# A change to a kernel

A Trainium2 kernel in raw Bass. Each change is traced through the code before it is run; then its result is given, and at the end why.

## The inputs

From the reference program:

~~~python
D_MODEL = 1024
BATCH = 1
SEQ = 256
DEPTH = 1
PLE_DIM = 256
D_FF = 2816
N_HEADS = 8
N_KV_HEADS = 2
HEAD_DIM = 64
HEADS_PER_GROUP = N_HEADS // N_KV_HEADS
NSA_WIDTH = N_HEADS * HEAD_DIM
KV_WIDTH = N_KV_HEADS * HEAD_DIM
S5_WIDTH = D_MODEL - NSA_WIDTH
S5_GROUP = 16
S5_GROUPS = S5_WIDTH // S5_GROUP
S5_STATE = 64
CMP_LEN = 32
CMP_STRIDE = 16
CMP_HIDDEN = 256
SEL_BLOCK = 64
SEL_TOPK = 16
WINDOW = 512
Q_BLOCK = 128
ROPE_THETA = 10000.0
RMS_EPS = 1e-6
NEG = -1e30
BIG = 1e9
IN_COLS = NSA_WIDTH + 6 * KV_WIDTH + 3 * N_HEADS + S5_WIDTH
DEPTH_2 = 2
CTX_LEN = 256
GRID_W = 64
N_BRANCH = 3
BRANCH_W = D_MODEL // 2
RET_HEADS = 4
RET_DK = BRANCH_W // RET_HEADS
DIFF_HEADS = 4
DIFF_DV = BRANCH_W // DIFF_HEADS
DIFF_DQK = DIFF_DV // 2
MLP_GROUPS = 4
MLP_GW = BRANCH_W // MLP_GROUPS
CHUNK = 128
RET_CHUNK = 128
ROPE_BASE = 10000.0
EPS = 1e-6
KV_SIZES = (BRANCH_W, BRANCH_W, BRANCH_W, BRANCH_W)
REST_SIZES = (BRANCH_W,) * 7 + (N_BRANCH * D_MODEL,)
def setup_inputs(seed=0):
    out = dict(first_inputs(seed))
    for name, value in second_inputs(seed + 1).items():
        if name != "x":
            out[name + "_2"] = value
    return out
def setup_inputs(seed=0):
    import zlib
    import numpy as np
    out = dict(_drawn_inputs(seed))
    spreads = {}
    factors = {'norm_mix': 3.14,
     'cmp_pe_k': 8.0,
     'cmp_pe_v': 2.784,
     's5_a_re': 8.0,
     's5_a_im': 2.718,
     's5_log_dt': 2.754,
     's5_b_re': 3.87,
     's5_b_im': 3.838,
     's5_c_re': 3.842,
     's5_c_im': 3.794,
     's5_b_glu': 8.0,
     'norm_ffn2': 2.827,
     'norm_ple': 6.127,
     'g_post_2': 2.675,
     'diff_lambda_q_2': 4.123,
     'diff_lambda_k_2': 8.0}
    for name, (base, spread) in spreads.items():
        noise = np.random.default_rng([zlib.crc32(name.encode()), seed]).standard_normal(out[name].shape)
        drawn = base * np.exp(spread * noise) if base else spread * noise
        out[name] = jnp.asarray(drawn.astype(out[name].dtype))
    for name, factor in factors.items():
        out[name] = (out[name] * factor).astype(out[name].dtype)
    return out
~~~

## The kernel

This version passes the check below. Parts that the changes do not touch are left out, as marked.

~~~python
from contextlib import ExitStack
import numpy as np
import concourse.bass as bass
from concourse import mybir
ACT = mybir.ActivationFunctionType
ALU = mybir.AluOpType
AX_X = mybir.AxisListType.X
F32 = mybir.dt.float32
F32R = mybir.dt.float32r
I32 = mybir.dt.int32
BF16 = mybir.dt.bfloat16
P = 128
AREA = 25472
D = 1024
KT = D // P
T = 256
# ... lines 17 to 22 left out
HEADS, HD = 8, 64
# ... lines 24 to 26 left out
CH = 4
NC = T // CH
# ... lines 29 to 52 left out
def stream_plan():
# ... lines 54 to 60 left out
    names.extend([("u", j) for j in range(4)] + [("kc",), ("vc",)])
# ... lines 62 to 67 left out
    names.extend([("plew", c) for c in range(2)] + [("pleg", j) for j in range(KT)])
# ... lines 69 to 77 left out
SPLIT_KINDS = ("ffn1", "ffn2", "u", "kc", "vc", "q", "ks", "kw", "vg", "pleg", "dk", "dq", "dv", "dg",
               "rk", "rq", "rv", "rg", "mv", "mu", "mg", "mlog", "wbo", "wo", "wout")
UNIT_WIDTH = lambda name: BW if name[0] == "wbo" and name[3] == 1 else UW
SPLIT_UNITS = [name for name in UNITS if name[0] in SPLIT_KINDS]
SPLIT = {name: n for n, name in enumerate(SPLIT_UNITS)}
FU = 3 * FT
LOW = {}
for _name in SPLIT_UNITS:
    _who = "pool" if _name[0] in ("wout", "pleg") else "dve"
    LOW[_name] = (_who, 1 + sum(1 for w, _ in LOW.values() if w == _who))
PACK = [
    ("g_ffn1", 8), ("g_mix", 8), ("g_ffn2", 8), ("g_ple", 8), ("g_final", 8), ("g_pre", 16), ("g_post", 16),
    ("b_mod", 48), ("pT", 512), ("ident", 128), ("ones", 128), ("rot64", 128), ("steps", 256),
]
PACK1 = [
    ("a_re", 16), ("a_im", 16), ("log_dt", 16), ("s5_d", 4), ("b_glu", 4), ("b_re", 512),
    ("b_im", 512), ("c_re", 512), ("c_im", 512), ("pe", 32), ("w2k", 128), ("w2v", 128),
    ("cos1", 256), ("sin1", 256), ("causal", 128), ("cmask", 32), ("cneg", 32), ("gmask", 2),
]
PACK2 = [
    ("lamq", 256), ("lamk", 256), ("ret_logit", 16), ("wsT", 1024), ("rot128", 128),
    ("cosr", 256), ("sinr", 256), ("cosd", 256), ("sind", 256), ("dist", 512), ("jrow", 4),
]
width = lambda parts: sum(n for _, n in parts)
OFF = {}
for _parts, _base in ((PACK, 0), (PACK1, width(PACK)), (PACK2, width(PACK))):
    for _k, (_name, _n) in enumerate(_parts):
# ... lines 105 to 111 stand in the diff
    + [(("cmpk",), "act"), (("cmpv",), "act"), (("s5y", 3), "dve"), (("turn",), "act"), (("kcmp",), "act"), (("vcmp",), "dve")]
    + [(("glu", j), "act") for j in range(4)]
    + [(("cscore",), "dve"), (("cprob",), "act")]
)
BANK_USES += [(None, None)] * (-len(BANK_USES) % 4)
BANK_USES += [(("wout", j), "dve") for j in range(KT)]
BANK_USES += [(("plew", _j), "act") for _j in range(4)] + [(("pleg", _j), "act") for _j in range(KT)]
for _l in range(LAYERS):
    for _n, _part in enumerate(HEAD_PARTS[_l] + SLOT_PARTS[_l]):
        _tiles, _who = (4 if _l == 0 else 2, "dve") if _part == "mv" else (4, "act")
        for _j in range(4):
            if _j < _tiles:
                BANK_USES += [((_part, _l, _j), _who)]
            _rope = RING_ROPES[_l].get(4 * (_n - len(HEAD_PARTS[_l])) + _j)
            if _rope:
                BANK_USES += [(("rope", _rope, _l, half), "dve") for half in range(2)]
    for _f in range(KT):
        BANK_USES += [(("mlog", _l, _b, _f), "act") for _b in range(3)]
        BANK_USES += [(("wbo", _l, _b, _f), "dve") for _b in range(3)]
    BANK_USES += [(("wo", _l, j), "act") for j in range(KT)]
    if _l == 0:
        BANK_USES += [(("woc", _l, j), "act") for j in range(LATE_HALF, KT)]
BANK = {}
_taken = {"act": 0, "dve": 0}
for _n, (_name, _eng) in enumerate(BANK_USES):
# ... lines 137 to 139 left out
    BANK[_name] = (_n % 4, _n, _eng, _taken[_eng])
NORMED = [0, 8, 16, 24]
# ... lines 142 to 168 left out
def two_block_kernel(nc, stream, mod_stream, cond, pack, pack2, bs_rows, x_in, ctx_in, out):
    with ExitStack() as es:
# ... lines 171 to 210 left out
        area = sb("area", [P, AREA])
# ... lines 212 to 241 left out
        cpow = cut(NST, 2, CH * 32)
        uT = cut(4, CH, NC)
        flat_u = area[:, Area.at - T * 4:Area.at]
        scan_decay = cut(NST, NC)
        lag = cut(CH - 1, 4, P)
        s5v = cut(24, NST)
        at_bT = Area.at
        bT = cut(CH, 2, 4 * P)
# ... lines 250 to 262 left out
        pwp = area[:, at_tables:at_tables + KT * T].rearrange("p (a b) -> p a b", a=KT)
# ... lines 264 to 304 left out
        def bank(b, a=0, n=512):
            return ps[:, 512 * b + a:512 * b + a + n]
# ... lines 307 to 312 left out
        units_multiplied = sem("units_multiplied")
        act_evac = sem("act_evac")
# ... lines 315 to 322 left out
        normed_ready = sem("normed_ready")
# ... lines 324 to 330 left out
        S = {}
        def s(name):
            if name not in S:
                S[name] = sem(name)
            return S[name]
        EV = {"act": act_evac, "dve": dve_evac}
        def wait_taken(eng, name):
            _, _, who, count = BANK[name]
            eng.wait_ge(EV[who], count)
# ... lines 340 to 392 left out
        def _(pe):
            def unit(name, rounds=0):
# ... lines 395 to 408 left out
            all_p, all_t = slice(0, P), slice(0, T)
            def sumsq(n, tokens=T, at=0, b=7, tiles=range(KT)):
                for k in tiles:
                    pe.wait_ge(squares_ready, KT * n + k + 1)
                    src = (sq if n < 6 else sq2)[:, k, at:at + tokens]
                    m = pe.matmul(bank(b, 0, tokens), c("ones"), src, start=(k == 0), stop=(k == KT - 1), skip_group_check=True)
                    if k == KT - 1:
                        m.then_inc(sumsq_ready, 1)
            def ffn(tag, n_norm, n_ffn):
                sumsq(n_norm, T)
                def first_up():
                    wts = [split_unit((tag, w, 0)) for w in ("w1", "w3")]
                    for k in range(KT):
                        pe.wait_ge(normed_ready, NORMED[n_norm] + k + 1)
                        for half in range(2):
                            m = exact(bank(4, T * half, T), wts[half], (all_p, slice(P * k, P * k + P)),
                                      hn, (all_p, k, slice(0, T)), k == 0 and half == 0, k == KT - 1)
                            if k == KT - 1:
                                m.then_inc(units_multiplied, 1)
                def up(f, body=0):
                    for half, w in enumerate(("w1", "w3")):
                        wt = split_unit((tag, w, f), body)
                        for k in range(KT):
                            m = exact(bank(4 + f % 4, T * half, T), wt, (all_p, slice(P * k, P * k + P)),
                                      hn, (all_p, k, slice(0, T)), k == 0 and half == 0, k == KT - 1)
                        m.then_inc(units_multiplied, 1)
                def down(f, body=0, hidden=0):
                    wt = split_unit((tag, "w2", f), body)
                    pe.wait_ge(hidden_ready, FT * n_ffn + f + 1 + hidden)
                    for j in range(KT):
                        m = exact(bank(j // 2, T * (j % 2), T), wt, (all_p, slice(P * j, P * j + P)),
# ... lines 440 to 449 left out
            pe.wait_ge(consts_loaded, 16 * NC_DMAS)
            ffn("ffn1", 0, 0)
            sumsq(1, T)
            def project_pair(names, tokens, sem_, counts):
                wts = [split_unit(name) for name in names]
                for name in names:
                    bank_free(pe, name)
                for k in range(KT):
                    pe.wait_ge(sem_, counts[k])
                    for name, wt in zip(names, wts):
                        m = exact(bank(BANK[name][0], 0, tokens), wt, (all_p, slice(P * k, P * k + P)),
                                  hn, (all_p, k, slice(0, tokens)), k == 0, k == KT - 1)
                        if k == KT - 1:
                            m.then_inc(units_multiplied, 1)
            def project(name, tokens=T, cols=None, kt=KT, src=None):
                split = name in SPLIT
                wt = split_unit(name) if split else unit(name)
                bank_free(pe, name)
                b = BANK[name][0]
                for k in range(kt):
                    if split:
                        m = exact(bank(b, 0, tokens), wt, (all_p, slice(P * k, P * k + P)), hn, (all_p, k, slice(0, tokens)),
                                  k == 0, k == kt - 1)
                    else:
# ... lines 474 to 480 stand in the diff
                if k >= 2:
                    pe.wait_ge(s("bt_copied"), k - 1)
                for part in range(2):
                    for j in range(4):
                        m = pe.transpose(bank(4 + 2 * (k % 2) + part, P * j, P), bpow[k][:, part, P * j:P * j + P], c("ident"))
                m.then_inc(s("bt_turned"), 1)
            def lags():
                bank_free(pe, ("lags",))
                b = BANK["lags",][0]
                for j in range(4):
                    for part in range(2):
                        for r in range(4):
                            i = 4 * j + r
                            m = pe.matmul(ps[32 * r:32 * r + 32, 512 * b + 96 * j:512 * b + 96 * j + 96],
                                          bpow[0][:, part, 32 * i:32 * i + 32], cpow[:, i, part, 0:96],
                                          start=(part == 0), stop=(part == 1), skip_group_check=True)
                m.then_inc(s("lags_made"), 1)
            def s5_in(j):
                if j == 0:
                    pe.wait_ge(s("bt_copied"), 4)
                else:
                    pe.wait_ge(s("s5_prod"), j)
                wait_taken(pe, ("u", j))
                for part in range(2):
                    for q in range(CH):
                        for r in range(4):
                            rows = slice(32 * r, 32 * r + 32)
                            o = bank(4 + r, NC * part, NC)
                            w = bT[rows, q, part, P * j:P * j + P]
                            if q == 0:
                                m = pe.matmul(o, w, uT[rows, j, 0, :], start=True, stop=False, skip_group_check=True)
                            else:
                                m = pe.matmul(o[:, 1:NC], w, uT[rows, j, CH - q, 0:NC - 1], start=False, stop=(q == CH - 1),
                                              skip_group_check=True)
                m.then_inc(s("s5_bu"), 1)
            def s5_out(j):
                bank_free(pe, ("s5y", j))
                if j == 0:
                    wait_taken(pe, ("lags",))
# ... lines 520 to 522 left out
                for t in range(CH):
                    for part in range(2):
                        for r in range(4):
                            pe.matmul(ps[32 * r:32 * r + 32, 512 * b + NC * t:512 * b + NC * t + NC],
                                      cpow[:, 4 * j + r, part, 32 * t:32 * t + 32], x[:, part, r, :],
                                      start=(t == 0 and part == 0), stop=(t == 0 and part == 1), skip_group_check=True)
                for t in range(1, CH):
                    for q in range(1, t + 1):
                        m = pe.matmul(bank(b, NC * t, NC), lag[:, t - q, j, :], uT[:, j, q, :], start=False, stop=(q == t),
                                      skip_group_check=True)
                m.then_inc(s("s5_y"), 1)
            rotations = [[6], [0, 1], [2, 3], [4, 5]]
            turned_tiles = [("kc",), ("q", 1), ("q", 3), ("kw",)]
            def rotate(n):
                bank_free(pe, ("rot", n))
                wait_taken(pe, turned_tiles[n])
                for h_, z in enumerate(rotations[n]):
                    m = pe.matmul(bank(BANK["rot", n][0], T * h_, T), c("rot64"), zq[:, z, :], start=(h_ == 0), stop=True,
                                  skip_group_check=True)
                m.then_inc(s("rotated"), 1)
            def project_gates(cc_):
                wt = split_unit(("vg", cc_))
                for tt in range(2):
                    if cc_ == 0:
                        bank_free(pe, ("vg", tt))
                    for k in range(3 * cc_, min(3 * cc_ + 3, KT)):
                        m = exact(bank(BANK["vg", tt][0], 0, 280), wt, (all_p, slice(280 * (k - 3 * cc_), 280 * (k - 3 * cc_) + 280)),
# ... lines 550 to 555 stand in the diff
            turn_input(2)
# ... lines 557 to 563 stand in the diff
            project(("q", 1))
            project(("q", 2))
            rotate(1)
            project(("q", 3))
            project(("ks",))
            s5_out(0)
            s5_in(1)
            project(("kw",))
            rotate(2)
            project_gates(0)
            rotate(3)
            project_gates(1)
            s5_out(1)
            s5_in(2)
            project_gates(2)
            s5_out(2)
            s5_in(3)
            for cc_ in range(4):
                wts = [unit((tag, cc_)) for tag in ("cmpk", "cmpv")]
                if cc_ == 0:
                    pe.wait_ge(s("blk_ready"), 2)
                    for tag in ("cmpk", "cmpv"):
                        bank_free(pe, (tag,))
                for lp in range(4 * cc_, 4 * cc_ + 4):
                    for kv, tag in enumerate(("cmpk", "cmpv")):
# ... lines 589 to 594 left out
            def scores(p):
# ... lines 596 to 603 left out
                rows = [slice(HD * g, HD * g + HD) for g in range(2)]
                o = [bank(4 + 2 * (p % 2) + g) for g in range(2)]
                for g in range(2):
                    pe.matmul(o[g][:, 0:P], zq[rows[g], j, 0:P], zq[rows[g], 4 + br, 0:P], start=True, stop=False, skip_group_check=True)
                for g in range(2):
                    pe.matmul(o[g][:, P:3 * P], zq[rows[g], j, P:2 * P], zq[rows[g], 4 + br, 0:2 * P],
# ... lines 610 to 659 left out
            for cc_ in range(2):
                wt = unit(("glu", cc_))
                for j in (2 * cc_, 2 * cc_ + 1):
# ... lines 663 to 690 left out
            wts = [split_unit(("wout", j)) for j in range(2)]
            for n, k in enumerate((4, 5, 6, 7, 0, 1, 2, 3)):
                if k >= 4:
                    pe.wait_ge(s("s5_low"), k - 3)
                else:
                    pe.wait_ge(s("o_taken"), k + 1)
                for j in range(2):
                    m = exact(bank(BANK["wout", j][0], 0, T), wts[j], (all_p, slice(P * k, P * k + P)),
                              hn, (all_p, k, slice(0, T)), n == 0, n == KT - 1)
                    if n == KT - 1:
                        m.then_inc(units_multiplied, 1)
            for j in range(2, KT):
                wt = split_unit(("wout", j))
                bank_free(pe, ("wout", j))
                for k in range(KT):
                    m = exact(bank(BANK["wout", j][0], 0, T), wt, (all_p, slice(P * k, P * k + P)),
                              hn, (all_p, k, slice(0, T)), k == 0, k == KT - 1)
                m.then_inc(units_multiplied, 1)
            ffn("ffn2", 2, 1)
            sumsq(3, T, T, 6)
            for cc_ in range(2):
                wt = unit(("plew", cc_))
                for j in range(4):
                    if j % 2 == 0:
# ... lines 715 to 726 stand in the diff
                if j >= 3:
                    sumsq(5, 2 * T, tiles=[j - 3])
            def context_half(name):
                wt = split_unit(name)
                bank_free(pe, name)
                pe.wait_ge(s("ctx_modulated"), KT)
                for k in range(KT):
                    exact(bank(BANK[name][0], T, T), wt, (all_p, slice(P * k, P * k + P)),
                          hn, (all_p, k, slice(T, 2 * T)), k == 0, k == KT - 1)
            def residual_halves(names):
                wts = [w_parts(name) for name in names]
                for k in range(KT):
                    pe.wait_ge(s("modulated"), k + 1)
                    for name, wt in zip(names, wts):
                        m = exact(bank(BANK[name][0], 0, T), wt, (all_p, slice(P * k, P * k + P)),
                                  hn, (all_p, k, slice(0, T)), False, k == KT - 1)
                        if k == KT - 1:
                            m.then_inc(units_multiplied, 1)
            context_half(("dk", 0, 0))
            sumsq(5, 2 * T, tiles=range(KT - 3, KT))
            pe.wait_ge(block2_loaded, 32)
            context_half(("dk", 0, 1))
            def project2(name, l, tokens, ctx_by_tile=False):
                wt = split_unit(name)
                bank_free(pe, name)
                o = bank(BANK[name][0], 0, tokens)
                for k in range(KT):
                    if ctx_by_tile:
                        pe.wait_ge(s("ctx_modulated"), KT * l + k + 1)
                    m = exact(o, wt, (all_p, slice(P * k, P * k + P)), hn, (all_p, k, slice(0, tokens)), k == 0, k == KT - 1)
                    if k == (3 if tokens > T else 5):
                        head_sum()
                m.then_inc(units_multiplied, 1)
            def project_values(part, l, cc_, tiles):
                wt = split_unit((part, l, cc_))
                for tt in range(tiles):
                    if cc_ == 0:
                        bank_free(pe, (part, l, tt))
                    for k in range(2):
                        m = exact(bank(BANK[part, l, tt][0]), wt, (all_p, slice(BW * k, BW * k + BW)),
                                  hn, (all_p, 2 * cc_ + k, slice(P * tt, P * tt + P)), cc_ == 0 and k == 0, cc_ == 3 and k == 1,
                                  x_stationary=True)
                    if part == "mv" and cc_ == 3 and tt < tiles - 1:
# ... lines 770 to 793 left out
            def diff(l, step):
                nd = len(DIFF[l])
                if step < nd:
# ... lines 797 to 801 left out
                    for m_ in range(2):
                        rows = slice(HD * m_, HD * m_ + HD)
                        keys = slice(T * st, 2 * T)
                        q0 = T * st + P * qt
                        pe.matmul(bank(4 + m_, T * st, 2 * T - T * st), diffz[rows, 4 + hh, q0:q0 + P], diffz[rows, hh, keys],
# ... lines 807 to 889 left out
            for l in range(LAYERS):
# ... lines 891 to 899 left out
                else:
                    for j in range(LATE_HALF, KT - 1):
                        merged_context(j)
                    sumsq(7, b=5)
                    merged_context(KT - 1)
                    project_pair([("dq", l, 0), ("dq", l, 1)], T, s("modulated"), [KT + k + 1 for k in range(KT)])
# ... lines 906 to 909 left out
                    for j in range(4):
                        project2(("rq", l, j), l, T)
                        if j == 1:
                            sumsq(8, T, T, 6)
# ... lines 914 to 919 left out
                for cc_ in range(4):
                    project_values("dv", l, cc_, 4)
                    if l == 1 and cc_ == 1:
# ... lines 923 to 951 left out
                for f in range(KT):
                    for b in range(3):
                        project2(("mlog", l, b, f), l, tok)
                    for b in range(3):
# ... lines 956 to 960 left out
                        for k in range(4):
                            c0 = BW * (b % 2) + P * k
                            m = exact(bank(BANK["wbo", l, b, f][0], 0, tok), wt, (all_p, slice(c0, c0 + P)),
                                      (branch_hi[b], branch_lo[b]), (all_p, k, slice(0, tok)), k == 0, k == 3)
                        if b != 0:
                            m.then_inc(units_multiplied, 1)
                def merge_out(name, tiles=range(KT), at=0, tokens=tok, bank_of=None):
                    b = BANK[bank_of or name][0]
                    for k in tiles:
                        pe.wait_ge(s("y_low"), KT * name[1] + k + 1)
                        y = [v.rearrange("p (a b) -> p a b", a=1) for v in merged_parts(name[1], k)]
                        m = exact(bank(b, 0, tokens), w_parts(name), (all_p, slice(P * k, P * k + P)),
                                  y, (all_p, 0, slice(at, at + tokens)), k == 0, k == KT - 1)
# ... lines 974 to 983 left out
                def merged_context(j):
                    bank_free(pe, ("woc", 0, j))
                    merge_out(("wo", 0, j), at=T, tokens=T, bank_of=("woc", 0, j)).then_inc(units_multiplied, 1)
# ... lines 987 to 992 left out
                for j in range(2, KT):
                    split_unit(("wo", l, j))
                    bank_free(pe, ("wo", l, j))
                    if l == 0 and j >= LATE_HALF:
                        merge_out(("wo", l, j), tokens=T).then_inc(s("half_merged"), 1)
# ... lines 998 to 1001 left out
                    else:
                        sumsq(6 + 3 * l, tok, tiles=[j - 2])
# ... lines 1004 to 1006 left out
                else:
                    sumsq(6 + 3 * l, tok, tiles=(KT - 2, KT - 1))
        @block.scalar
        def _(act):
# ... lines 1011 to 1021 left out
            def root(n, src, tokens, sumsq_sem, count, width, done, col=0):
                if sumsq_sem is not None:
                    act.wait_ge(sumsq_sem, count)
                link(act.activation(lnr[:, col:col + tokens], src, ACT.Ln, bias=eps[:, 0:1], scale=1.0 / width))
                act.activation(rstd[:, col:col + tokens], lnr[:, col:col + tokens], ACT.Exp, scale=-0.5).then_inc(done, 1)
            done = [0]
            def high_part(name, body=0):
# ... lines 1029 to 1033 left out
                act.activation(w_parts(name)[0][:, 0:w], ring[:, u % RING, 0:w], ACT.Copy).then_inc(hi_ready, 1)
# ... lines 1035 to 1045 left out
            def ffn(tag, n):
# ... lines 1047 to 1049 left out
                def gated_high(f, count):
                    act.wait_ge(s("gated"), count)
                    act.activation(hid[0][:, f % 4, :], sil[:, f % 4, :], ACT.Copy).then_inc(s("hid_high"), 1)
# ... lines 1053 to 1087 left out
            def take(name, dst, func=ACT.Copy, tokens=T, unit=None, **kw):
                prepare(unit or name)
                product(act, *(unit or name))
                act.activation(dst, bank(BANK[name][0], 0, tokens), func, **kw).then_inc(act_evac, 1)
            def hn_high(n):
                for k in range(KT):
                    act.wait_ge(s("norm_full"), KT * n + k + 1)
                    act.activation(hn[0][:, k, 0:T], sq[:, k, 0:T], ACT.Copy).then_inc(s("hn_high"), 1)
# ... lines 1096 to 1098 left out
            squares(0, h, consts_loaded, [16 * NC_DMAS] * KT)
            high_parts(2)
            root(0, bank(7, 0, T), T, sumsq_ready, 1, D, rstd_ready)
            hn_high(0)
            high_parts(1)
            act.wait_ge(s("cond_loaded"), 32)
            for st in range(2):
                act.activation(cond_silu(st), cond_silu(st), ACT.Silu).then_inc(cs_ready, 1)
            ffn("ffn1", 0)
            act.wait_ge(s("turns_ready"), 1)
            act.activation(costab[:, :, :], costab[:, :, :], ACT.Sin, scale=TWO_PI)
            act.activation(sintab[:, :, :], sintab[:, :, :], ACT.Sin, scale=TWO_PI).then_inc(s("tables_ready"), 1)
            root_table()
            high_parts(2)
            squares(1, h, resid_ready, [k // 2 + 1 for k in range(KT)])
            root(1, bank(7, 0, T), T, sumsq_ready, 2, D, rstd_ready)
            hn_high(1)
            high_parts(1)
            def take_input(j):
                prepare(("u", j))
                product(act, "u", j)
                act.activation(uT[:, j, :, :], bank(BANK["u", j][0], 0, T).rearrange("p (c r) -> p r c", r=CH), ACT.Copy)\
                    .then_inc(act_evac, 1)
            def copy_turned(k):
                act.wait_ge(s("bt_turned"), k + 1)
# ... lines 1124 to 1133 stand in the diff
            take_input(3)
            copy_turned(2)
            copy_turned(3)
# ... lines 1137 to 1149 stand in the diff
            def fill(kv, src):
                bv = blk[:, kv, :].rearrange("p (l g c) -> p c g l", l=16, g=2)
                sv = src.rearrange("p (c l two) -> p c l two", l=8, two=2)
                for g in range(2):
                    for par in range(2):
                        for half in range(2):
                            m = act.activation(bv[HD * par:HD * par + HD, 0:NCMP, g, 8 * half:8 * half + 8],
                                               sv[HD * g:HD * g + HD, half:half + NCMP, :, par], ACT.Copy)
                m.then_inc(s("blk_filled"), 1)
            act.wait_ge(s("blk_cleared"), 2)
            fill(1, vcT)
            take(("q", 2), zq[:, 2, :])
            take(("q", 3), zq[:, 3, :])
            take(("ks",), zq[:, 4, :])
            act.wait_ge(s("roped"), 1)
            fill(0, zq[:, 6, :])
            take(("kw",), zq[:, 5, :])
            prepare(("vg", 2))
            product(act, "vg", 2)
            for tt in range(2):
                b = BANK["vg", tt][0]
                act.activation(gates[:, tt, :], bank(b, 256, 24), ACT.Sigmoid)
                act.activation(vtok[:, tt, :], bank(b, 0, 280), ACT.Copy).then_inc(act_evac, 1)
            for kv, tag in enumerate(("cmpk", "cmpv")):
                product(act, tag, 3)
                rows = slice(32 * kv, 32 * kv + 32)
                act.activation(gelu_rows[rows, :], bank(BANK[tag,][0], 0, 256)[rows, :], ACT.Gelu_apprx_tanh).then_inc(act_evac, 1)
            for j in range(4):
                wait_taken(act, ("s5y", j))
                act.activation(yg[:, j, :], yg[:, j, :], ACT.Gelu_apprx_tanh).then_inc(s("gelu_ready"), 1)
            act.wait_ge(s("cmp_turned"), 1)
            act.activation(ghid.rearrange("p k (h c) -> p k h c", h=2), bank(BANK["turn",][0], 0, P).rearrange("p (h k c) -> p k h c", h=2, k=2),
                           ACT.Copy).then_inc(act_evac, 1)
            act.wait_ge(s("kcmp"), 1)
            for g in range(2):
                m = act.activation(kbd[HD * g:HD * g + HD, 16 * g:16 * g + 16], bank(BANK["kcmp",][0], 0, 16)[HD * g:HD * g + HD, :],
                                   ACT.Copy)
            m.then_inc(act_evac, 1)
            for j in range(4):
                take(("glu", j), sg[:, j, :], ACT.Sigmoid, unit=("glu", j // 2), bias=c("b_glu", j, j + 1))
            act.wait_ge(s("cmp_shifted"), 1)
            act.activation(cex, csc, ACT.Exp, scale=HD ** -0.5).then_inc(s("cmp_exp"), 1)
            for step in range(12):
                if step < 8:
                    act.wait_ge(s("maxes"), step + 1)
                    st = stat[:, step % 3, :]
                    for g in range(2):
                        for qt in range(2):
                            v = slice(P * qt, P * qt + P + P * qt)
# ... lines 1199 to 1201 left out
                if step == 0:
                    act.wait_ge(s("cmp_probsT"), 1)
                    act.activation(pct, bank(BANK["cprob",][0], 0, 2 * P), ACT.Copy).then_inc(act_evac, 1)
                if 2 <= step <= 9:
# ... lines 1206 to 1209 left out
                    act.activation(pt[:, p % 2, :, :], ps[:, 0:1024].rearrange("p (g c) -> p g c", g=2)[:, :, 0:384], ACT.Copy)\
                        .then_inc(s("pt_ready"), 1)
                if step in (3, 4):
                    for j in (2 * step - 6, 2 * step - 5):
                        act.wait_ge(s("s5_out"), j + 1)
                        act.activation(hn[0][:, 4 + j, 0:T], oT[:, 4 + j, :], ACT.Copy).then_inc(s("s5_high"), 1)
                if step >= 5 and step % 2 == 1:
                    j = (step - 5) // 2
                    act.wait_ge(s("weighed"), 2 * j + 2)
                    act.activation(hn[0][:, j, 0:T], bank(2 + j % 2, 0, T), ACT.Copy).then_inc(s("o_high"), 1)
            n_wout = BANK["wout", 0][3]
            root_table()
            for k in range(KT):
                prepare(("wout", k))
                squares(2, h, dve_evac, [n_wout + k for k in range(KT)], range(k, k + 1))
            wait_taken(act, ("glu", 3))
            act.dma_start(pk[:, width(PACK):width(PACK + PACK2)], pack2).then_inc(block2_loaded, 16)
            act.dma_start(hc[:, :, :], ctx_in).then_inc(block2_loaded, 16)
            root(2, bank(7, 0, T), T, sumsq_ready, 3, D, rstd_ready)
            hn_high(2)
            high_parts(1)
            ffn("ffn2", 1)
            root_table()
            act.wait_ge(block2_loaded, 32)
# ... lines 1234 to 1244 stand in the diff
                    if k in parts:
                        prepare(parts[k])
                    act.wait_ge(scaled_ready[st], KT * l + k + 1)
                    v = slice(T * st, T * st + T)
                    act.activation(hn[0][:, k, v], sq2[:, k, v], ACT.Identity, bias=mods[:, l, k, st:st + 1])\
                        .then_inc(s(("x_high", "ctx_high")[st]), 1)
            act.wait_ge(s("cond_kept"), 2)
            modulated_high(0, 1, {4: ("pleg", 1)})
            for j in range(KT + 2):
                if j < KT:
                    take(("pleg", j), plg[:, j, :], ACT.Sigmoid)
                if j == KT - 1:
                    root_table()
                if j >= 2:
                    k = j - 2
                    act.wait_ge(resid_ready, 8 + k + 1)
                    act.activation(sq[:, k, 0:T], h[:, k, :], ACT.Square)
                    act.activation(sq[:, k, T:2 * T], h[:, k, :], ACT.Square, scale=c("g_final", k, k + 1)).then_inc(squares_ready, 1)
            act.wait_ge(sumsq_ready, 6)
            link(act.activation(lnr[:, 0:T], bank(7, 0, T), ACT.Ln, bias=eps[:, 0:1], scale=1.0 / D))
            act.activation(aux[:, 8, 0:T], lnr[:, 0:T], ACT.Exp, scale=-1.0).then_inc(s("final_square"), 1)
            act.activation(rstd[:, 0:T], lnr[:, 0:T], ACT.Exp, scale=-0.5).then_inc(rstd_ready, 1)
            act.wait_ge(rstd_ready, 5)
            act.wait_ge(s("final_mean"), 1)
# ... lines 1269 to 1272 left out
            def diff(l, step):
# ... lines 1274 to 1282 left out
                if 1 <= step <= nd:
# ... lines 1284 to 1287 left out
                    act.activation(aux[:, 6 + n % 2, T * st:2 * T], bank(6, T * st, 2 * T - T * st), ACT.Copy)\
# ... lines 1289 to 1294 left out
            def scale_keys(l):
                act.wait_ge(s("k_turned"), 8 * l + 4)
                for hh in range(2):
                    for tt in range(2):
                        for dr in range(2):
                            m = act.activation(ktok[:, dr, T * hh + P * tt:T * hh + P * tt + P], bank(4, T * hh + P * tt, P), ACT.Copy,
# ... lines 1301 to 1328 left out
            def branch_high(l, b):
                tok = 2 * T if l == 0 else T
                for g in range(4):
# ... lines 1332 to 1336 left out
                    act.activation(branch_hi[b][:, g, 0:tok], branches[b][:, g, 0:tok], ACT.Copy).then_inc(s("branch_high"), 1)
# ... lines 1338 to 1345 left out
            for l in range(LAYERS):
# ... lines 1347 to 1357 left out
                def take_part(part, js):
                    t_ = 2 * T if part[1] == "k" else tok
                    z, at = (diffz if part[0] == "d" else retz), (0 if part[1] == "k" else 4)
                    for j in js:
                        take((part, l, j), z[:, at + j, 0:t_], tokens=t_)
# ... lines 1363 to 1398 left out
                for tt in range(4):
                    take(("dv", l, tt), diffv[:, tt, :], tokens=BW, unit=("dv", l, 3))
                if l == 0:
                    act.wait_ge(s("lay_dve"), 3)
                for slot, name in enumerate(slot_units(l)):
# ... lines 1404 to 1407 left out
                    if part == "dg":
                        take(name, diffz[:, 8 + j, 0:tok], ACT.Silu, tokens=tok)
                        if slot >= DIFF_SLOT[l]:
                            root_table()
                    if part == "rk":
                        take(name, retz[:, j, 0:2 * T], tokens=2 * T)
                    if part == "rq":
                        take(name, retz[:, 4 + j, 0:tok], tokens=tok)
                    if part == "rv" and j == 3:
                        for tt in range(4):
                            take(("rv", l, tt), retv[:, tt, :], tokens=BW, unit=name)
                    if part == "rg":
                        take(name, retz[:, 8 + j, 0:tok], tokens=tok)
                    if part == "mu" and j == 0:
                        act.wait_ge(s("diff_scaled"), HEAD_AT[l + 1])
                    if part == "mu":
                        take(name, mlpu[:, j, 0:tok], tokens=tok)
                    if part == "mg":
                        take(name, mlpu[:, 4 + j, 0:tok], ACT.Silu, tokens=tok)
# ... lines 1427 to 1449 left out
                def y_high(k):
                    act.wait_ge(s("merged"), KT * l + k + 1)
                    act.activation(merged_parts(l, k)[0][:, 0:tok], ymrg[:, k, 0:tok], ACT.Copy).then_inc(s("y_high"), 1)
                for f in range(KT):
                    if 2 <= f < (5 if l == 0 else KT):
                        y_high(f - 2)
                    for b in range(3):
# ... lines 1457 to 1461 left out
                        take(("mlog", l, b, f), aux[:, 3 * (f % 2) + b, 0:tok], ACT.Sigmoid, tokens=tok)
# ... lines 1463 to 1470 left out
                def keep_scaled(j, at, o):
                    st = at // T
                    return act.activation(unnormed[:, j, at:at + T], o, ACT.Copy, scale=pgate[:, l, j, st:st + 1])
                act.wait_ge(mods_ready, (3, 7)[l])
                for j in range(KT):
# ... lines 1476 to 1487 left out
                    keep_scaled(j, 0, bank(BANK["wo", l, j][0], 0, T)).then_inc(act_evac, 1)
                root(6, bank(7, 0, T), T, sumsq_ready, (7, 11)[l], D, s("out_rstd"))
                def take_context(j):
# ... lines 1491 to 1493 left out
                    act.activation(unnormed[:, j, T:2 * T], o, ACT.Copy, scale=pgate[:, 0, j, 1:2]).then_inc(act_evac, 1)
        @block.vector
        def _(dve):
# ... lines 1497 to 1502 left out
            def norm(n, gain):
                dve.wait_ge(rstd_ready, n + 1)
                for k in range(KT + 2):
# ... lines 1506 to 1508 left out
                    if k >= 2:
                        dve.wait_ge(s("hn_high"), KT * n + k - 1)
                        tt_(hn[1][:, k - 2, 0:T], sq[:, k - 2, 0:T], hn[0][:, k - 2, 0:T].bitcast(F32), ALU.subtract)\
                            .then_inc(normed_ready, 1)
# ... lines 1513 to 1701 left out
            def state_space(j):
                dve.wait_ge(s("s5_y"), j + 1)
                in_order = lambda v: v.rearrange("p (c r) -> p c r", r=CH)
                stt(in_order(yg[:, j, :]), uT[:, j, :, :].rearrange("p r c -> p c r"), c("s5_d", j, j + 1),
                    bank(BANK["s5y", j][0], 0, T).rearrange("p (r c) -> p c r", r=CH), ALU.mult, ALU.add)\
# ... lines 1707 to 1709 left out
            low_until(("kc",))
# ... lines 1711 to 1827 left out
            def modulated(l, st, x, gain, r, lows={}):
                v = slice(T * st, T * st + T)
# ... lines 1830 to 1839 left out
            def add_out(l, st, x, done, tiles):
                v = slice(T * st, T * st + T)
# ... lines 1842 to 1854 left out
            for j in range(KT):
                wait_taken(dve, ("pleg", j))
                link(tt_(plg[:, j, :], plg[:, j, :], pwp[:, j, :], ALU.mult))
# ... lines 1858 to 2102 left out
        def _(pool):
# ... lines 2104 to 2143 left out
            link(ts(col(GS), col(GS), INV2PI, None, ALU.mult))
            link(ts(col(GS), col(GS), 0.5, -0.5, ALU.min, ALU.max))
            link(ts(col(GC), col(GS), 0.25, None, ALU.add))
            link(ts(col(K), col(GC), MAGIC, MAGIC, ALU.add, ALU.subtract))
            tt_(col(GC), col(GC), col(K), ALU.subtract).then_inc(s("angle_ready"), 1)
            exact_exp(col(R), col(LRE))
            link(ts(col(TMP), col(GS), 4.0, None, ALU.mult))
            link(ts(col(K), col(TMP), MAGIC, MAGIC, ALU.add, ALU.subtract))
            tt_(col(G4), col(TMP), col(K), ALU.subtract)
            link(tt_(col(R4), col(R), col(R), ALU.mult))
            tt_(col(R4), col(R4), col(R4), ALU.mult).then_inc(s("fourth_ready"), 1)
            pool.wait_ge(s("angle_sin"), 1)
            link(tt_(col(LR), col(R), col(COS), ALU.mult))
            link(ts(col(PR), col(LR), 1.0, None, ALU.subtract))
            link(tt_(col(QI), col(R), col(SIN), ALU.mult))
            pool.wait_ge(s("norm2_inverted"), 1)
            for dst, x, y, op in ((CR, PR, QI, ALU.add), (CI, QI, PR, ALU.subtract)):
                link(tt_(col(dst), col(x), c("a_re"), ALU.mult))
                link(tt_(col(TMP), col(y), c("a_im"), ALU.mult))
                link(tt_(col(dst), col(dst), col(TMP), op))
                tt_(col(dst), col(dst), col(DEN), ALU.mult).then_inc(s("coefs_ready"), 1)
                pool.wait_ge(s("coefs_ready"), 1 if dst == CR else 2)
            wide = lambda v: v.rearrange("p (a b) -> p a b", b=32)
            cp = lambda part, k: cpow[:, :, part, 32 * k:32 * k + 32]
# ... lines 2168 to 2174 stand in the diff
            def decay_tables(l, hh):
                n = 4 * l + hh
                f, b = dmat[:, hh, :], aux[:, 9, :]
                three = lambda v: v.rearrange("p (a b) -> p a b", a=2)
                pool.wait_ge(s("decay_exp"), 2 * n + 1)
                link(pool.affine_select(out=three(f), in_=three(f), compare_op=ALU.is_ge, fill=0.0, base=0,
                                        pattern=[[-P, 2], [1, T]], channel_multiplier=-1))
                pool.wait_ge(s("decay_exp"), 2 * n + 2)
                pool.affine_select(out=three(b), in_=three(b), compare_op=ALU.is_ge, fill=0.0, base=0,
                                   pattern=[[P, 2], [-1, T]], channel_multiplier=1).then_inc(s("decay_masked"), 1)
                pool.wait_ge(s("decay_masked"), 2 * n + 1)
                pool.tensor_tensor(f, f, b, ALU.add).then_inc(s("decay_masked"), 1)
            def ret(l, step):
                if step < len(RET[l]) and RET[l][step][0] == 0:
                    n, (st, hh) = RET_AT[l] + step, RET[l][step]
                    k = 4 * l + hh
                    if hh == 0:
                        pool.wait_ge(s("states_ready"), 2 * l + 2)
                    if n >= 2:
                        pool.wait_ge(s("ret_out"), n - 1)
                    pool.wait_ge(s("state_decay"), 2 * k + 2)
                    for dr in range(2):
                        v = slice(T * dr, T * dr + T)
                        pool.tensor_tensor(aux[:, 2 + n % 2, v], retz[:, 4 + hh, 0:T], aux[:, 4 + k % 2, v], ALU.mult)\
# ... lines 2199 to 2215 left out
def weight_stream(a):
# ... lines 2217 to 2233 left out
    kc, vc, ks, vs, kw, vw = (w[:, at[n]:at[n + 1]] for n in range(6))
    for name, part in (("kc", kc), ("vc", vc), ("ks", ks), ("kw", kw)):
# ... lines 2236 to 2252 left out
    for n in range(2):
        put(("plew", n), ple[4 * n:4 * n + 4].transpose(1, 0, 2))
# ... lines 2255 to 2360 left out
~~~

## The check

Each version is built for the chip and then run in the instruction-level simulator with its race detector on. The run must end, and the outputs must be finite and agree with the reference within bounds. A version can fail by a data race, a semaphore race, a deadlock, NaN or inf, wrong values, a read of memory that it has not written, or a refusal by the build. The simulator fills memory that was never written with NaN and refuses most reads of bytes that still belong to an earlier tile.

## Change 1, to the kernel above

~~~diff
--- before.py
+++ after.py
@@ -105,7 +105,7 @@
         OFF[_name] = (_base + width(_parts[:_k]), _n)
 NPK = width(PACK) + max(width(PACK1), width(PACK2))
 BANK_USES = (
-    [(("u", j), "act") for j in range(4)] + [(("kc",), "act"), (("vc",), "act"), (("lags",), "act")]
+    [(("lags",), "act")] + [(("u", j), "act") for j in range(4)] + [(("kc",), "act"), (("vc",), "act")]
     + [(("q", 0), "act"), (("rot", 0), "dve"), (("q", 1), "act"), (("q", 2), "act"), (("rot", 1), "dve"), (("q", 3), "act")]
     + [(("ks",), "act"), (("s5y", 0), "dve"), (("kw",), "act"), (("rot", 2), "dve")]
     + [(("vg", 0), "act"), (("vg", 1), "act"), (("rot", 3), "dve"), (("s5y", 1), "dve"), (("s5y", 2), "dve")]
@@ -474,7 +474,6 @@
                         m = pe.matmul(bank(b, 0, tokens), wt[:, P * k:P * k + P], src[:, k, 0:tokens],
                                       start=(k == 0), stop=(k == kt - 1))
                 m.then_inc(units_multiplied, 1)
-            project_pair([("u", 0), ("u", 1)], T, normed_ready, [NORMED[1] + k + 1 for k in range(KT)])
             def turn_input(k):
                 if k == 0:
                     pe.wait_ge(s("decay_ready"), 1)
@@ -550,6 +549,8 @@
                                   hn, (all_p, k, slice(P * tt, P * tt + P)), k == 0, k == KT - 1, x_stationary=True)
                 m.then_inc(units_multiplied, 1)
             turn_input(0)
+            lags()
+            project_pair([("u", 0), ("u", 1)], T, normed_ready, [NORMED[1] + k + 1 for k in range(KT)])
             turn_input(1)
             project(("u", 2))
             project(("u", 3))
@@ -557,7 +558,6 @@
             turn_input(3)
             project(("kc",))
             project(("vc",))
-            lags()
             s5_in(0)
             project(("q", 0))
             rotate(0)
@@ -715,12 +715,13 @@
                         b = BANK["plew", 2 * cc_ + j // 2][0]
                         if cc_ == 0 and j == 0:
                             pe.wait_ge(resid_ready, 8)
+                        if cc_ == 1 and j == 0:
+                            sumsq(4)
                     for k in range(2):
                         m = pe.matmul(bank(b, T * (j % 2), T), wt[:, P * (2 * j + k):P * (2 * j + k) + P],
                                       c("pT", T * k, T * k + T), start=(k == 0 and j % 2 == 0), stop=(k == 1),
                                       skip_group_check=True)
                 m.then_inc(units_multiplied, 1)
-            sumsq(4)
             project_pair([("pleg", 0), ("pleg", 1)], T, normed_ready, [NORMED[3] + k + 1 for k in range(KT)])
             for j in range(2, KT):
                 project(("pleg", j))
@@ -1124,10 +1125,17 @@
                 b = 4 + 2 * (k % 2)
                 act.activation(bT[:, k, :, :].rearrange("p a b -> p (a b)"), ps[:, 512 * b:512 * b + 1024], ACT.Copy)\
                     .then_inc(s("bt_copied"), 1)
+            copy_turned(0)
+            act.wait_ge(s("lags_made"), 1)
+            act.wait_ge(s("lag_cleared"), 1)
+            for r in range(4):
+                rows = slice(32 * r, 32 * r + 32)
+                m = act.activation(lag[rows, :, :, 32 * r:32 * r + 32],
+                                   bank(BANK["lags",][0], 0, 384)[rows, :].rearrange("p (j l o) -> p l j o", j=4, l=CH - 1), ACT.Copy)
+            m.then_inc(act_evac, 1)
             take_input(0)
             load_mod(act, EARLY_MODS + 1)
             take_input(1)
-            copy_turned(0)
             copy_turned(1)
             take_input(2)
             load_mod(act, EARLY_MODS + 2)
@@ -1137,13 +1145,6 @@
             take(("kc",), zq[:, 6, :])
             load_mod(act, EARLY_MODS + 3)
             take(("vc",), vcT)
-            act.wait_ge(s("lags_made"), 1)
-            act.wait_ge(s("lag_cleared"), 1)
-            for r in range(4):
-                rows = slice(32 * r, 32 * r + 32)
-                m = act.activation(lag[rows, :, :, 32 * r:32 * r + 32],
-                                   bank(BANK["lags",][0], 0, 384)[rows, :].rearrange("p (j l o) -> p l j o", j=4, l=CH - 1), ACT.Copy)
-            m.then_inc(act_evac, 1)
             take(("q", 0), zq[:, 0, :])
             load_mod(act, EARLY_MODS + 4)
             take(("q", 1), zq[:, 1, :])
@@ -1234,11 +1235,14 @@
             for k in range(KT):
                 act.activation(sq[:, k, T:2 * T], hc[:, k, :], ACT.Square).then_inc(squares_ready, 1)
             squares(4, h, resid_ready, [4 + k // 2 + 1 for k in range(KT)])
-            for j in range(4):
-                take(("plew", j), pwp[:, 2 * j:2 * j + 2, :].rearrange("p a b -> p (a b)"), tokens=2 * T, unit=("plew", j // 2))
+            def take_embedding(js):
+                for j in js:
+                    take(("plew", j), pwp[:, 2 * j:2 * j + 2, :].rearrange("p a b -> p (a b)"), tokens=2 * T, unit=("plew", j // 2))
+            take_embedding((0, 1))
             root(4, bank(7, 0, T), T, sumsq_ready, 5, D, rstd_ready)
             hn_high(3)
             prepare(("pleg", 0))
+            take_embedding((2, 3))
             root(3, bank(6, 0, T), T, sumsq_ready, 4, D, s("ctx_rstd"), T)
             def modulated_high(l, st, parts={}):
                 for k in range(KT):
@@ -2168,7 +2172,7 @@
             pool.tensor_copy(cp(0, 0), wide(c("c_re")))
             ts(cp(1, 0), wide(c("c_im")), -1.0, None, ALU.mult).then_inc(s("outs_ready"), 1)
             pool.memset(lag, 0.0).then_inc(s("lag_cleared"), 1)
-            pool.wait_ge(s("lags_made"), 1)
+            pool.wait_ge(s("bt_turned"), CH)
             pool.memset(blk, 0.0).then_inc(s("blk_cleared"), 1)
             pool.memset(kbd, 0.0).then_inc(s("blk_cleared"), 1)
             low_until(("wout", KT - 1))
~~~

### Trace

1. Hunks in order.
   - BANK_USES: ("lags",) moves from index 6 to index 0.
   - PE: `project_pair` of u0/u1 leaves its place before `turn_input`. It now runs after `turn_input(0)` and a moved `lags()`. The old `lags()` call goes.
   - PE: `sumsq(4)` (bank 7) moves from after the plew loop to the start of `cc_ == 1`.
   - ACT: `copy_turned(0)` and the lag evacuation move ahead of `take_input(0)`; the old block goes.
   - ACT: the plew takes split into (0, 1) before root(4), and (2, 3) after `prepare(("pleg", 0))`.
   - Pool: the wait before the blk memset changes from lags_made 1 to bt_turned CH = 4.

2. Bank table. `BANK[_name] = (_n % 4, ...)` now gives lags bank 0, u0..u3 banks 1, 2, 3, 0, kc 1 and vc 2. q0 stays at index 7, bank 3, and every later bank is unchanged. ACT counts become lags 1, u0..u3 2 to 5, kc 6, vc 7. The new ACT program evacuates lag, u0, u1, u2, u3, kc, vc, so increment 1 really is the lag copy and increment 7 is vc. The counts fit.

3. Is bank 0 free when `lags()` writes it? The last users are ffn1's down products in banks 0-3. PE runs `sumsq(1, T)` first, which waits squares_ready up to 16. ACT makes square 7 of norm 1 only after resid_ready 4, from `[k // 2 + 1 for k in range(KT)]`. That stands for all four bank pairs having been added to h. Bank 0 is drained, whatever `bank_free` does for index 0.

4. Are banks 4-7 free for the earlier transposes? `turn_input(0)` uses banks 4 and 5, last written by ffn up. Each `down` waits `hidden_ready` through the last f, so the up banks have been consumed. Bank 7 holds sumsq(1), which root(1) reads on ACT. `turn_input(1)` writes banks 6 and 7, but it still follows `project_pair`. Its normed_ready wait comes after rstd_ready 2, hence after the read of bank 7. Leaving `turn_input(1)` behind the pair closes that conflict.

5. First trips, PE against ACT:
   - PE: turn 0 makes bt_turned 1; lags makes lags_made 1; then the pair, turn 1, u2, u3.
   - ACT: copy_turned(0) needs bt_turned 1; lag needs lags_made 1 and lag_cleared 1; then u0, u1, copy_turned(1), u2, u3.
   - u3 at index 4 reuses bank 0 and needs lag evacuated (count 1), which ACT does before u0. turn 2 needs bt_copied 1 and turn 3 needs bt_copied 2; ACT gives the second after u1.
   - kc in bank 1 needs u0 taken, vc in bank 2 needs u1, q0 in bank 3 needs u2, and rot 0 in bank 0 needs u3.
   
   No cycle appears between these two queues.

6. Can lag_cleared be late because of PE? Pool performs `pool.memset(lag, 0.0)` before its wait on bt_turned, and the printed pool waits ahead of it are angle_sin, norm2_inverted and coefs_ready. None depends on a u projection. The lag bytes are cleared before ACT overwrites the diagonal blocks.

7. Does the early `lags()` read finished operands? It reads `bpow[0]` and `cpow[:, i, part, 0:96]`, powers 0 to 2. `turn_input(0)` waits `decay_ready` 1 before the transposes of all four bpow. Pool writes cpow power 0 and signals outs_ready; the writers of powers 1 and 2 and of decay_ready are in left-out lines. The old call also stood behind normed_ready and later unit waits. If the powers are written after decay_ready, the move races. The printed code does not settle this. The decay_ready wait now gates PE before the u projection, where the setup chain would naturally be complete.

8. Could decay_ready itself depend on something ACT now delays (take_input(0)'s prepare, load_mod EARLY_MODS + 1)? The producer is left out. Visible pool preparation needs only early ACT results, and `high_parts(2)` and `high_parts(1)` still run before the new block, so u0 and u1 keep their lookahead. No cycle is shown.

9. Pool's blk memset. If blk lies over bpow, lags_made would no longer cover turns 1-3. The new wait, bt_turned 4, is raised by turn 3's last transpose, after lags on PE. The Trainium skill's TensorE page says matmuls start and complete in program order, and a transpose is a matmul there, so the lags reads of bpow[0] are also over. Turn 3 depends on copies 0 and 1 only, and ACT waits blk_cleared after copy_turned(3). There is no loop. ACT's q0 take used to follow lags_made late; it still follows bt_turned 4 through copy_turned(3).

10. s5 users. `s5_out(0)` does `wait_taken(pe, ("lags",))`, now count 1, which is exactly the lag copy's increment. `s5_in(0)` waits bt_copied 4 before overwriting banks 4-7 and waits u0 taken, count 2. uT is written later than before relative to decay_ready, which only tightens any scratch use of flat_u.

11. Lag accumulation. In each quadrant r the order is part 0 with start, then part 1, for each j, before the next j starts. A later start clears bits only after the earlier pair has closed. The new bank does not alter this.

12. Plew side. PE: sumsq(3) raises sumsq_ready 4, then plew unit 0, then sumsq(4) raises 5, then plew unit 1. ACT: squares(4) is issued before take_embedding((0, 1)), so PE's sumsq(4) is never held by a take. root(4) waits 5 and hn_high(3) follows. Takes 2 and 3 need unit 1 multiplied, and PE reaches that without an ACT take: plew 2 and 3 use banks 2 and 3, drained by resid_ready 8. Bank 7's earlier readers ended in ffn2.

13. Does PE's pleg pair interlock with the later takes? pleg 0 and 1 use banks 0 and 1, which takes 0 and 1 free. pleg 2 needs take 2, which ACT issues after hn_high(3); that waits for DVE's norm 3, fed by root(4). pwp halves 4-7 are written before any pleg take, and DVE reads pwp only after `wait_taken(dve, ("pleg", j))`. Evacuation order 0, 1, 2, 3, pleg is kept.

14. `prepare(("pleg", 0))` now precedes `prepare(("plew", 1))`. The body is left out. `take` already calls prepare twice with the same unit, and the counter `done = [0]` points to a monotone list, so a repeated or earlier name should do nothing.

15. Weighing: banks, counts, queue order and the replaced pool wait all close. The riskiest new access is the early read of cpow powers 1 and 2 in `lags()`, whose nearest guard is `pe.wait_ge(s("decay_ready"), 1)`. Whether it covers the cpow writer is unseen. A race there is the chief alternative, and a cycle through decay_ready's producer comes next. The forecast is a pass.

Verdict before the run: it passes the check (chance of passing: 77 in 100).

### Result

The version failed with a data race.

~~~text
RaceCondition: Single-core race (core 0)
READ(area) without proper synchronization with prior op WRITE(area) which is Activation instruction #185, but this READ is only synchronized with Activation instructions through #184.
Prior Instruction I-8705 : ACT Activation wait:S[units_multiplied]>=72 out=[dt.float32@area_set+23168:[[25472, 128], [1, 256]]] in=[dt.float32@ps_set+1024:[[4096, 128], [1, 256]], 0, 1, 0] func=ActivationFunctionType.Copy  update:S[act_evac]++1
Current Instruction I-8719 : ACT Activation wait:S[blk_cleared]>=2 out=[dt.float32@area_set+24448:[[25472, 64], [1, 15], [32, 8]]] in=[dt.float32@area_set+23168:[[25472, 64], [2, 120]], 0, 1, 0] func=ActivationFunctionType.Copy 
~~~

## Trying a fix

ACT I-8705 reads PSUM column 1024, which is 512 * 2, and writes 256 columns at area+23168: it is `take(("vc",), vcT)`. I-8719 is the first copy of `fill(1, vcT)`; it reads those bytes, synchronized only through Activation #184, while the write is #185. Before the change vc was index 5, bank 1, shared with q1 at index 9. PE's `bank_free` for q1 likely waited for vc's evacuation, and ACT's take of q1 waits for that product. The new `BANK_USES` puts vc at index 6, bank 2, whose next user is q2; `take(("q", 2), ...)` stands after the fill. q1 now follows kc. `blk_cleared` proves nothing about vcT. The fill needs vc's own evacuation count, 7; waiting there keeps the new bank order. The fill from `zq[:, 6, :]` has `roped`.

~~~diff
--- before.py
+++ after.py
@@ -1159,4 +1159,5 @@
                 m.then_inc(s("blk_filled"), 1)
             act.wait_ge(s("blk_cleared"), 2)
+            wait_taken(act, ("vc",))
             fill(1, vcT)
             take(("q", 2), zq[:, 2, :])
~~~

`wait_taken` waits for `act_evac` 7, raised by the vc copy itself, so every read of vcT follows its write. ACT has already issued that copy, so no cycle arises. The later increments of q0 and q1 come from the same in-order engine after the seventh, as for PE's existing waits. No count or space changes. The remaining risk is a second ordering lost with the bank rotation, or a fault in the plew part, which the run had not reached. Chance of passing: 85 in 100.

The patched version passed the check.

The run confirms that the wait for vc's own count closes the reported race and that no other fault stops the simulation; the patched version was not run on a chip. The patch cures the fault and keeps every hunk. It gives up only freedom to start the fill before the vc copy completes. The protection by `bank_free` before the change is a guess at a left-out body, and no run tested the plew hunks alone.

## Why change 1 failed

Under this check, a read on ACT of what ACT itself wrote needs a completion edge; queue order is not one. The message reports one read that lacks such an edge. Before the change the edge was, as far as the printed lines let one infer, borrowed: q1 shared vc's bank, so its product, which ACT waits for ahead of the fill, carried vc's evacuation. For a chip this is unclear: the Trainium skill's VectorE page warns about adjacent same-engine operations, ScalarE accumulators included, but here the q0 and q1 takes intervene.

The trace in hindsight. Step 2 computed the shift ("kc 1 and vc 2") and closed with "The counts fit". Step 5 then used bank reuse only to look for cycles, and stopped its list at q0 and rot 0. No step took `fill(1, vcT)` as a read and asked which wait orders it after `take(("vc",), vcT)`.

One more line of step 5, for q1 and q2, would have shown it. Step 9 followed `blk_cleared` for blk, bpow and cycles, but not for the vcT source of the activation waiting on it.

Step 15 named early cpow reads in `lags()` as the chief risk. The patched version keeps that order, and its simulator run reports no race there. Step 15's claim that "banks, counts, queue order and the replaced pool wait all close" did not hold for the read of vcT.

To carry over. When a table edit changes which tile precedes which in a rotating PSUM bank, list each tile's next bank user and check every read of its evacuated SBUF copy, on the evacuating engine too, that relied on that user's wait for completion.
